# A change to a kernel

A Trainium2 kernel in raw Bass. Each change is traced through the code before it is run; then its result is given, and at the end why.

## The inputs

From the reference program:

~~~python
D_MODEL = 1024
BATCH = 1
SEQ = 512
DEPTH = 2
CHUNK = 64
HEAD_DIM = 64
ROPE_THETA = 10000.0
EPS = 1e-6
NEG_INF = -1e30
A_Q_HEADS = 8
A_KV_HEADS = 2
A_WINDOW = 128
A_WIN_CHUNKS = A_WINDOW // CHUNK
B_HEADS = 8
B_PREV_CHUNKS = 8
B_MAX_REL = 128
C_HEADS = 8
C_V_DIM = 2 * HEAD_DIM
Q_BLOCK = 128
A_Q = A_Q_HEADS * HEAD_DIM
A_KV = A_KV_HEADS * HEAD_DIM
A_W = A_Q
B_W = B_HEADS * HEAD_DIM
EVEN_IN = A_Q + 2 * A_KV + A_W + 4 * B_W
EVEN_MIX = A_W + B_W
C_QK = C_HEADS * 2 * HEAD_DIM
C_W = C_HEADS * C_V_DIM
ODD_IN = 2 * C_QK + 2 * C_W
N_EVEN = (DEPTH + 1) // 2
N_ODD = DEPTH // 2
EVEN_SIZES = (A_Q, A_KV, A_KV, A_W, B_W, B_W, B_W, B_W)
N_A_LAYERS = DEPTH // 2
N_B_LAYERS = DEPTH - N_A_LAYERS
DN_ALPHA = (2 * DEPTH) ** 0.25
DN_BETA = (8 * DEPTH) ** -0.25
SSD_EXPAND = 2
SSD_D_INNER = SSD_EXPAND * D_MODEL
SSD_HEAD_DIM = 64
SSD_N_HEADS = SSD_D_INNER // SSD_HEAD_DIM
SSD_N_GROUPS = 8
SSD_HEADS_PER_GROUP = SSD_N_HEADS // SSD_N_GROUPS
SSD_D_STATE = 128
def setup_inputs(seed=0):
    out = dict(first_inputs(seed))
    for name, value in second_inputs(seed + 1).items():
        if name != "x":
            out[name + "_2"] = value
    return out
def setup_inputs(seed=0):
    import zlib
    import numpy as np
    out = dict(_drawn_inputs(seed))
    spreads = {}
    factors = {'ev_norm': 8.0,
     'ev_a_q_norm': 8.0,
     'ev_a_k_norm': 8.0,
     'ev_a_sinks': 8.0,
     'ev_b_q_norm': 8.0,
     'ev_b_k_norm': 8.0,
     'od_norm': 3.398,
     'od_q_norm': 6.374,
     'od_k_norm': 6.62,
     'od_lambda_k1': 3.255,
     'od_lambda_k2': 5.13,
     'od_subln': 7.354,
     'ssd_conv_b_2': 50.256,
     'ssd_D_2': 27.32,
     'ssd_norm_g_2': 25.755,
     'kv_norm_g_2': 8.0,
     'kv_up_k_2': 2.795,
     'q_norm_g_2': 8.0,
     'ffn_conv_b_2': 6.657}
    for name, (base, spread) in spreads.items():
        noise = np.random.default_rng([zlib.crc32(name.encode()), seed]).standard_normal(out[name].shape)
        drawn = base * np.exp(spread * noise) if base else spread * noise
        out[name] = __import__('jax').numpy.asarray(drawn.astype(out[name].dtype))
    for name, factor in factors.items():
        out[name] = (out[name] * factor).astype(out[name].dtype)
    return out
~~~

## The kernel

This version passes the check below. Parts that the changes do not touch are left out, as marked.

~~~python
import math
from contextlib import ExitStack
from dataclasses import dataclass, field
import concourse.bass as bass
from concourse import mybir
import numpy as np
F32 = mybir.dt.float32
F32R = mybir.dt.float32r
I32 = mybir.dt.int32
ACT = mybir.ActivationFunctionType
ALU = mybir.AluOpType
AX = mybir.AxisListType
# ... lines 13 to 39 left out
def cols(ap, k, n=128):
    return ap[:, k * n:(k + 1) * n]
def blocks(ap, n):
    return ap.rearrange("p (a b) -> p a b", b=n)
STEPS = {
    "pe": ("mm", "mm_half", "mm_tok", "ones", "blk", "score", "flip", "pv", "feat", "va_t", "dt_t", "cumsum",
           "bc_t", "x_t", "cb", "u_mm", "cum_t", "cum_b", "y_mm"),
    "act": ("w_hi", "table", "sq", "ln", "rs", "split_hi", "gate", "va_in", "qsq", "exp", "sink", "flip_a",
            "sub_sq", "lam_e", "conv0", "z_in", "xsilu", "zsilu", "bt", "u_in", "cc_e", "sg_e", "dt_in", "dt_abs",
            "dt_e", "dt_ln", "a_exp", "ct_hi", "sel", "wend_e", "gsq", "gln", "grs", "msq", "ln_out", "ln_hi", "csq",
            "f0", "fsilu", "sine", "lat", "q_in", "v_a", "head_hi", "gate_in", "gate_s"),
    "dve": ("nrm", "split_lo", "v_in", "va_out", "bias_s", "bias_m", "neg_sink", "neg_g", "qk_n", "rope_add",
            "mask", "add_b", "mn", "sink_mn", "flip_d", "sink_x", "sums", "rec", "o_n", "y_g", "res_add", "acc",
            "lam_m", "lam_r", "lam_d", "lam_o", "sub_g", "sub_e", "sub_a", "rec2", "mix_c", "mix_d", "tap", "xs",
# ... lines 54 to 64 left out
LENGTHS = {"mm": 681, "mm_half": 362, "mm_tok": 681, "ones": 857, "blk": 857, "turn0": 2000, "turn1": 2000, "cumsum": 960, "bc_t": 330, "dt_t": 270,
           "cb": 896, "cum_b": 240, "cum_t": 900, "sel": 210, "y_mm": 1750, "w_hi": 1048, "table": 1283, "conv0": 778, "f0": 778, "ln": 680,
           "exp": 0, "lam_e": 204, "sub_sq": 570, "sink": 283, "ln_out": 803, "dt_abs": 309, "dt_e": 309,
           "dt_ln": 309, "a_exp": 213, "wend_e": 311, "bt": 480, "nrm": 747, "qk_n": 750, "tap": 749, "ftap": 749,
           "y_d": 746, "gnrm": 746, "mask": 112, "bias_s": 285, "bias_m": 112, "neg_sink": 101, "neg_g": 101,
           "sink_mn": 159, "sink_x": 159, "sums": 168, "rec": 177, "rec2": 152, "mix_c": 160, "sub_e": 160,
           "sub_a": 160, "lam_m": 216, "lam_r": 220, "lam_d": 160, "lam_o": 154, "sub_g": 142, "xs": 418, "seg": 343,
# ... lines 72 to 77 left out
        self.ap, self.freed, self.idle = ap, [], True
class Use:
    def __init__(self, slot):
        self.slot, self.ap, self.freed, self.ready = slot, slot.ap, slot.freed, []
        slot.freed, slot.idle = [], False
    def release(self, *ends):
        self.slot.freed, self.slot.idle = list(ends), True
class Shared:
    def __init__(self, use):
        self.use, self.ap, self.left, self.ends = use, use.ap, 2, []
    def release(self, *ends):
        self.ends += ends
        self.left -= 1
        if not self.left:
            self.use.release(*self.ends)
# ... lines 93 to 97 left out
def ring(aps, freed=()):
    out = Ring([Slot(a) for a in aps])
    for s in out.slots:
        s.freed = list(freed)
# ... lines 102 to 131 left out
class Plan:
    def __init__(self, mem, T, weights):
# ... lines 134 to 141 left out
        self.ends = {}
# ... lines 143 to 145 left out
        self.at, self.ob = Ring(slots[3:6]), Ring(slots[6:8])
        self.pj3, self.ob3 = Ring(slots[0:3]), Ring(slots[5:8])
        self.tmp, self.long = ring(mem["tmp"]), ring(mem["long"])
# ... lines 149 to 174 left out
    def length(self, kind, o):
# ... lines 176 to 190 left out
        if kind in ("mn", "flip_d", "add_b", "mix_d", "head_lo", "down_lo"):
# ... lines 192 to 201 left out
        self.ends[step] = t + (PE_DEEP if name == "pe" else DMA_DEEP + 750 * (kind[:4] == "w_in") if kind in DMA else 0)
# ... lines 203 to 207 left out
    def start(self, rank, gen, last=False):
        task = Task(rank, gen, last)
        at = next((i for i, t in enumerate(self.tasks) if t.rank > rank), len(self.tasks))
        self.tasks.insert(at, task)
        try:
            self.forward(task)
        except StopIteration:
            self.tasks.remove(task)
    def run(self, *gens):
        for rank, gen in gens:
            self.start(rank, gen)
        while any(not (t.last and gens) for t in self.tasks):
            best, at = None, 0.0
            moved = False
            for task in list(self.tasks):
                while callable(task.step) and task.step():
# ... lines 224 to 247 left out
    def taken(self, ring):
        while not ring.free():
            yield ring.free
        return self.take(ring)
# ... lines 252 to 292 left out
    def weight(self, src):
        n = self.ask(src)
        while self.nsplit <= n:
            yield lambda: self.nsplit > n
        return self.w[n]
    def proj_g(self, x, srcs):
        u = Unit((yield from self.taken(self.pj)))
        k0, total = 0, sum(s.shape[1] for s in srcs)
        for src in srcs:
            w = yield from self.weight(src)
            for k in range(src.shape[1]):
                kk = k0 + k
                while x.t[kk] is None:
# ... lines 306 to 310 left out
    def proj_wide_g(self, x, srcs, banks=None):
# ... lines 312 to 314 left out
        for part in range(len(parts)):
            for i, s in enumerate(srcs):
# ... lines 317 to 319 left out
                for k in range(k0, k0 + s[part].shape[1]):
                    while x.t[k] is None:
# ... lines 322 to 328 left out
        while len(at) < len(srcs) or min(at) < total:
            while due() is None and not more():
# ... lines 331 to 342 left out
    def proj_border_g(self, x, srcs, done):
# ... lines 344 to 350 left out
        while len(us) < len(ns) or any(a != [total, total] for a in at):
            while more():
                us.append(Unit(self.take(banks)))
                at.append([0, 0])
            while due() is None and not more():
# ... lines 356 to 380 left out
    def proj_tok_g(self, x, srcs, us):
        k0, total = 0, sum(s.shape[1] for s in srcs)
        for src in srcs:
            w = yield from self.weight(src)
            n = src.shape[2]
            for k in range(src.shape[1]):
                kk = k0 + k
                while x.t[kk] is None:
# ... lines 389 to 393 left out
    def split_g(self, src, hi, lo, ready, freed, n=512):
# ... lines 395 to 399 left out
    def rms_g(self, bank, summed, srcs, toks, gain, x, freed, i=None):
# ... lines 401 to 403 left out
        l = yield from self.taken(self.tmp)
# ... lines 405 to 407 left out
        vs, ends = [], []
        for k in range(len(srcs) + 2):
            if k < len(srcs):
                v = yield from self.taken(self.tmp)
# ... lines 412 to 420 left out
    def halves_g(self, src, ready, dst, parts, freed=()):
        his, ends = [], []
# ... lines 423 to 426 left out
        dst.ready = ends
# ... lines 428 to 436 left out
        his, twice, ends = [], [], []
# ... lines 438 to 443 left out
        dst.ready = his + twice + ends
# ... lines 445 to 448 left out
    def qk_prep_g(self, u, gain, rope, key, pool, done):
        s = yield from self.taken(self.tmp)
        a = yield ("qsq", s, u)
        st = yield from self.taken(self.aux)
        r = yield from self.taken(self.tmp)
# ... lines 454 to 457 left out
        g = yield from self.taken(self.tmp)
# ... lines 459 to 461 left out
        g.ready = [b]
# ... lines 463 to 467 left out
    def rope_g(self, g):
        x = yield from self.taken(self.tmp)
        dst = yield from self.taken(self.tmp)
# ... lines 471 to 478 left out
        dst.ready = [b3]
        self.rope_used = [b1, b2]
        return dst
    def flip_g(self, blocks, n, ready, pts):
        pt = yield from self.taken(pts)
# ... lines 484 to 486 left out
        pt.ready = [(yield (on, pt, tb, t, 128 * n))]
        tb.release(pt.ready[0])
        return pt, t
class LayerNorm:
    def __init__(self, P, gain, bias, x=None):
        self.P, self.res, self.gain, self.bias, self.x = P, P.mem["res"], gain, bias, x
        self.kept = [[] for _ in range(8)]
        self.tok, self.c, self.after, self.squares, self.acc, self.freed = {}, {}, {}, [], None, None
    def center(self, k):
        P, x = self.P, self.res[:, k, :]
        self.c[k] = yield ("cen", x, self.pivot.ap, self.pivot.ready, self.tok[k], list(self.after.get(k, [])), 512)
        self.p_used.append(self.c[k])
        s = yield from P.taken(P.tmp)
        s.ready = [(yield ("csq", s.ap, s.freed, x, self.c[k], 512))]
        self.after[k] = list(s.ready)
        self.squares.append(s)
        if k == 5:
            self.shift = yield from P.taken(P.tmp)
# ... lines 505 to 520 left out
    def add(self, k, tok):
        P, res = self.P, self.res
        self.tok[k] = tok
        if k == 1:
            self.first = yield from P.taken(P.tmp)
# ... lines 526 to 541 left out
    def whole(self, k0):
        P = self.P
# ... lines 544 to 548 left out
        for k in range(k0, 8):
            self.s.append(Shared((yield from P.taken(P.tmp))))
        self.d = Shared((yield from P.taken(P.tmp)))
        self.pivot_t = self.p_used[:1]
    def half(self, i, toks):
        P, res, cs = self.P, self.res, HALF[i]
        part = lambda b: b.ap[:, cs]
        acc, shift, pivot, d = part(self.acc), part(self.shift), part(self.pivot), part(self.d)
        acc_t, shift_t, c, after = list(self.acc_t), list(self.shift_t), dict(self.c), {}
        used = list(self.p_used)
        for k in range(self.k0, 8):
            while toks[k] is None:
# ... lines 561 to 606 left out
class SquareNorm:
    def __init__(self, P, gain, x):
        self.P, self.res, self.gain, self.x, self.acc, self.freed = P, P.mem["res"], gain, x, None, None
        self.toks = [None] * 8
    def add(self, k, tok):
        P = self.P
        self.toks[k] = tok
        s = yield from P.taken(P.tmp)
        s.ready = [(yield ("sq", s.ap, s.freed, self.res[:, k, :], tok, 512))]
# ... lines 616 to 621 left out
    def whole(self, k0):
        self.k0, self.acc_t, self.acc, self.s = k0, self.acc.ready, Shared(self.acc), []
        for k in range(k0, 8):
            self.s.append(Shared((yield from self.P.taken(self.P.tmp))))
    def half(self, i, toks):
        P, cs = self.P, HALF[i]
        part = lambda b: b.ap[:, cs]
        acc, acc_t, done = part(self.acc), self.acc_t, list(self.toks)
        for k in range(self.k0, 8):
            while toks[k] is None:
# ... lines 632 to 637 left out
        bank = yield from P.taken(Ring([P.slots[3 + i]]))
# ... lines 639 to 641 left out
class Splits:
    def __init__(self, P, x, freed):
        self.P, self.res, self.x, self.freed = P, P.mem["res"], x, freed
# ... lines 645 to 650 left out
    def half(self, i, toks):
        x, cs = self.x, HALF[i]
        for k in range(self.k0, 8):
            while toks[k] is None:
# ... lines 655 to 657 left out
def outputs(P, y, srcs, evac, norm, third=lambda: [], wide=3, halves=1, begin=None):
    k0 = 8 - halves
    toks, parts = [None] * k0, ([None] * 8, [None] * 8)
    both = [[] for _ in range(halves)]
    def follow():
        for k in range(k0):
            while toks[k] is None:
# ... lines 665 to 681 left out
        norm.freed = P.fence()
# ... lines 683 to 688 left out
    yield from P.proj_halves_g(y, [srcs(j) for j in range(k0, 8)], lambda i, j, u: P.start(2, post_half(i, j, u)))
    return toks + both
@dataclass
class Tile:
    s: object
    p: object
    mn: object
    sm: object
# ... lines 697 to 699 left out
        self.P, self.sg, self.over = P, sg, over
# ... lines 701 to 719 left out
class Halves:
    def __init__(self, P, n):
        self.P, self.n, self.small = P, n, n <= 256
    def banks(self):
        P, n = self.P, self.n
# ... lines 725 to 727 left out
        else:
            while not P.sb.free(2):
# ... lines 730 to 733 left out
    def probs(self, pr):
# ... lines 735 to 737 left out
        else:
            while not pr.free(2):
# ... lines 740 to 744 left out
def even_layer(P, norm):
# ... lines 746 to 750 left out
        P.zeroed = [P.put("zero", z) for z in (l0[64:128, :], l1[0:64, :])]
# ... lines 752 to 754 left out
    def first_norm(i):
        cs = HALF[i]
        ss = []
        for k in range(8):
            s = yield from P.taken(P.tmp)
# ... lines 760 to 767 left out
        bank = yield from P.taken(P.aux)
# ... lines 769 to 787 left out
    def prep(fb, j, gain, rope, key, pool):
        u = yield from P.proj_g(x, [w[j]])
        while None in gates.t[0:4] or len(tgain) < 2:
# ... lines 791 to 793 left out
    def va_post(u):
        vf = yield from P.taken(P.tmp)
        t = yield ("va_in", vf, u)
        u.bank.release(t)
        bank = yield from P.taken(P.aux)
# ... lines 799 to 807 left out
        yield from P.proj_border_g(x, [w[j] for j in range(3)], lambda j, u: P.start(4, gates.first(j, u)))
# ... lines 809 to 829 left out
    def finish(fb, ob, mn, sm, ends):
        if fb < 4:
            sx = yield from P.taken(rl)
            t = yield ("sink_x", sx, mn.ap, negsink(fb), ends + [tneg])
            t = yield ("sink", sx.ap, t)
            t = yield ("sums", sm.ap, sx.ap, [t] + ends)
            sx.release(t)
            ends = ends + [t]
        t = yield ("rec", sm.ap, ends)
        o = yield from P.taken(P.tmp)
        t = yield ("o_n", o, ob, 64, sm.ap, ends + [t])
        mn.release(t)
        sm.release(t)
        f = yield ("feat", ob, o, t)
        o.release(f)
        while gates.t[fb] is None:
            yield lambda: gates.t[fb] is not None
        v = yield from P.taken(P.tmp)
        e = yield ("y_g", v, ob, None, gates.sg[:, fb, :], f, gates.t[fb])
        ob.release(e)
        yt[fb] = yield from P.split_g(v.ap, yH[:, fb, :], yL[:, fb, :], [e], [])
        v.release(yt[fb])
    def back(fb, i, kb0, halves, tiles, ob, mn, sm, ends):
        nb = halves.n // 128
        for hs in ([(0, 1)] if halves.small else [(0,), (1,)]):
            pt, t = yield from P.flip_g([cols(halves.p[hh], b) for hh in hs for b in range(nb)], nb * len(hs),
                                        [tiles[hh].expd for hh in hs], pts)
            if hs[-1]:
                for u in halves.p_uses:
                    u.release(t, *([] if halves.small else [t0]))
            t0 = t
            for at, hh in enumerate(hs):
                vs = [va[:, kb0 + b, hh * 64:hh * 64 + 64] if fb < 4 else
                      vb[:, kb0 + b, (2 * fb - 8 + hh) * 64:(2 * fb - 7 + hh) * 64] for b in range(nb)]
                t = yield ("pv", ob, (2 * i + hh) * 64, 64, [pt.ready, tv],
                           [cols(pt.ap, at * nb + b) for b in range(nb)], vs)
                ends.append(t)
            pt.release(t)
        if len(ends) == 16:
            P.start(2, finish(fb, ob, mn, sm, ends))
    def attend():
        while len(tv) < 5 or len(tb) < 8:
            yield lambda: len(tv) == 5 and len(tb) == 8
        for fb in range(8):
            kb = 0 if fb < 4 else fb
            while "q" not in got.get(fb, ()) or "k" not in got.get(kb, ()):
# ... lines 876 to 878 left out
            mn, sm = (yield from P.taken(rl)), (yield from P.taken(rl))
            ends = []
            for i in range(4):
# ... lines 882 to 893 left out
                if i == 3 and fb == 7:
                    scored.append(t)
                if fb < 4:
                    t = [(yield ("mask", g.s[0:64, :, n - 64:n], t))]
                    if i > 0:
                        t = [(yield ("mask", g.s[64:128, :, 0:64], t))]
                else:
                    w0 = 128 if i == 0 else 256
                    t = [(yield ("add_b", g.s[:, :, n - w0:n], bt[:, 2 * fb - 8:2 * fb - 6, 256 - w0:256], t, tb,
                                 2 * w0))]
                t = yield ("mn", mn.ap[:, 2 * i:2 * i + 2], g.s, t, mn.freed, 2 * n)
                if fb < 4:
                    t = yield ("sink_mn", mn.ap[:, 2 * i:2 * i + 2], negsink(fb), [t, tneg])
                yield from g.probs(pr)
                tiles = []
                for hh in range(2):
                    j = 2 * i + hh
                    e = yield ("exp", g.p[hh], g.s[:, hh, :], mn.ap[:, j:j + 1], sm.ap[:, j:j + 1], t,
                               [g.freed(g.p_uses), sm.freed], n)
                    tiles.append(Tile(g.s, g.p[hh], mn, sm, e))
                    ends.append(e)
                for u in g.uses:
                    u.release(*(a.expd for a in tiles))
                P.start(1, back(fb, i, kb0, g, tiles, ob, mn, sm, ends))
    y = Acts(yH, yL, 8)
    yt = y.t
    evac = lambda j, u, cs: ("res_add", res[:, j, cs], u, cs, [P.xload[0][j], P.xload[1][j]])
    rt, scored = [], []
    third = lambda: P.sb.slots[1:2] if scored else []
    P.run((1, attend()), (2, first_norm(0)), (3, first_norm(1)), (6, bias()), (8, stream()))
    return rt
def odd_layer(P, x, rt, parts, freed, over):
    mem, T = P.mem, P.T
    res, H, L = mem["res"], mem["xh"], mem["xl"]
    yH, yL = mem["yh"], mem["yl"]
    w = T["o_fm"]
    gates = Gates(P, mem["o_sg"], over)
    v = mem["o_v"]
    tv = []
    lam = mem["lam"]
    tl = []
    for j in range(2):
        lq, lk = (mem["lqk"][:, 128 * j + o:128 * j + o + 64] for o in (0, 64))
        t = P.put("lam_m", lq, lk, P.lload)
        t = P.put("lam_r", lam[:, j:j + 1], lq, t)
        tl.append(P.put("lam_e", lam[:, j:j + 1], t))
    t = P.put("lam_d", lam, tl)
    tlam = P.put("lam_o", lam, t)
    tsub = P.put("sub_g", P.V("subln"), P.pload)
    tgain = P.put("neg_g", P.V("od_qn"), P.pload)
    qs, ks, rl, rs, pr, pts = (ring(mem[n], over) for n in ("qz", "kz", "small", "r8", "o_pr", "o_pt"))
    got = {}
    def prep(h, j, gain, key, pool):
        u = yield from P.proj_g(x, [w[j]])
        while None in gates.t[0:4]:
            yield lambda: None not in gates.t[0:4]
        P.start(4, P.qk_prep_g(u, (P.V(gain), tgain), True, key, pool,
                               lambda dst: got.setdefault(h, {}).__setitem__(key, dst)))
        return u
    def v_post(b, half, u):
        t = yield ("v_in", v[:, b, half * 512:(half + 1) * 512], u, over)
        u.bank.release(t)
        tv.append(t)
    def stream():
        yield from P.proj_border_g(x, [w[j] for j in range(3)], lambda j, u: P.start(4, gates.first(j, u)))
        P.start(4, gates.first(3, (yield from P.proj_g(x, [w[3]]))))
        yield from prep(0, 8, "od_qn", "q", qs)
        yield from prep(0, 16, "od_kn", "k", ks)
        for half in range(2):
            us = []
            for r in (P.at, P.at, P.at, P.ob):
                us.append(Unit((yield from P.taken(r))))
            yield from P.proj_tok_g(x, [T["o_v"][half, j] for j in range(4)], us)
            for b in range(4):
                P.start(5, v_post(b, half, us[b]))
        for h in range(1, 8):
            yield from prep(h, 8 + h, "od_qn", "q", qs)
            u = yield from prep(h, 16 + h, "od_kn", "k", ks)
            for j in gates.beside.get(h, ()):
                u = yield from P.proj_g(x, [w[j]])
# ... lines 974 to 989 stand in the diff
        o = yield from P.taken(P.tmp)
        t2 = yield ("o_n", o, ob, 128, rr.ap[:, 4:8], [t, ends, to])
        rr.release(t2)
        f = yield ("feat", ob, o, [t2, ends])
        o.release(f)
        while gates.t[h] is None:
            yield lambda: gates.t[h] is not None
        z = yield from P.taken(P.tmp)
        e = yield ("y_g", z, ob, P.V("subln"), gates.sg[:, h, :], f, [gates.t[h], tsub])
# ... lines 999 to 1014 stand in the diff
        for h in range(8):
            while len(got.get(h, ())) < 2:
                yield lambda: len(got.get(h, ())) == 2
# ... lines 1018 to 1024 stand in the diff
                yield from g.banks()
                t = []
                for a in range(2):
                    t.append((yield ("score", g.s[:, a, :], [(q.ap[a], k.ap[a]), (q.ap[a], k.ap[2 + a])], i, 0,
                                     g.freed(g.uses), [q.ready, k.ready, P.zeroed], n)))
                if i == 3:
                    q.release(*t)
                    k.release(*t)
                if i == 3 and h == 7:
                    scored.append(t)
                t = yield ("mask", g.s[0:64, :, n - 64:n], t)
# ... lines 1036 to 1053 stand in the diff
    scored = []
    third = lambda: P.sb.slots[1:2] if scored else []
    P.run((1, attend()), (8, stream()))
@dataclass
class Group:
    xs: object
    z: object
    x_t: list
    z_t: list
    gate_t: list
def ssd(P, x, norm, over):
    mem, T = P.mem, P.T
    res, H, L = mem["res"], mem["xh"], mem["xl"]
    yH, yL = mem["sy_h"], mem["sy_l"]
    pj2, P.pj = P.pj, P.pj3
    tmps = P.tmp
    spare = tmps.slots[2:]
    P.tmp = Ring(tmps.slots[0:2])
    old = [over] + [s.freed for s in spare]
    dt, dta, cum, wend = (mem["dts"][:, j, :, :] for j in range(4))
    dec = {}
    def steps(u):
        s0, s1 = (yield from P.taken(P.tmp)), (yield from P.taken(P.tmp))
        t = yield ("dt_in", s1, u)
        u.bank.release(t)
        bank = yield from P.taken(P.at)
        t = yield ("dt_t", bank, s1, t)
        t = yield ("dt_b", s0, bank, t)
        bank.release(t)
        a = yield ("dt_abs", s1.ap[:, 0:128], s0.ap[:, 0:128], t)
        a = yield ("dt_e", s1.ap[:, 0:128], -1.0, a)
        a = yield ("dt_ln", s1.ap[:, 0:128], a)
        dec["dt"] = tdt = yield ("dt_o", dt, s0, s1, a, old)
        s0.release(tdt)
        s1.release(tdt)
        a = yield ("a_exp", P.B("alog", 0, 32), P.later)
        dec["dta"] = yield ("dta", dta, dt, a, tdt)
        yield from decay()
    def decay():
        cb = yield from P.taken(P.at)
        t = yield ("cumsum", cb, dta, dec["dta"])
        dec["cum"] = yield ("cum_n", cum, cb, t)
        ctb = yield from P.taken(P.at)
        t = yield ("cum_t", ctb, dta, dec["dta"])
        ct = mem["s_ct"]
        t = yield ("ct_hi", ct[0:32, :], ctb.ap[0:32, :], t, P.rope_used)
        t = yield ("ct_lo", ct[32:64, :], ctb.ap[0:32, :], ct[0:32, :], t)
        ctb.release(t)
        dec["ct"] = [t, (yield ("sel", mem["s_sel"][0:64, :], P.c(C_SEL, 32)[0:64, :], P.rope_used))]
        t2 = yield ("wend_a", wend, cb, cum, dec["cum"])
        cb.release(t2)
        t3 = yield ("wend_e", wend, t2)
        dec["wend"] = yield ("wend_m", wend, dt, t3)
    xr, zr = ring(mem["s_xbc"], old), ring(mem["s_z"], old)
    one = {n: ring([mem[n]], old) for n in ("s_bt", "s_xdt", "s_xw", "s_st", "s_u")}
    one["s_cbm"] = ring([blocks(spare[0].ap, 128)], old)
    seg, ec = ring([s.ap for s in spare[1:4]], old), ring([s.ap for s in spare[4:7]], old)
    got = {}
    normed = []
    def conv(G, j, ch, u):
        v = G.xs.ap[:, j, :]
        t = yield ("conv0", v, u, P.V("cb", ch), P.V("cw", 3 * 32 + ch), G.xs.freed)
        for tap in (2, 1, 0):
            t = yield ("tap", v, u, P.V("cw", tap * 32 + ch), 3 - tap, t)
        u.bank.release(t)
        G.x_t[j] = t
    def z_in(G, j, u):
        G.z_t[j] = yield ("z_in", G.z.ap[:, j, :], u, G.z.freed)
        u.bank.release(G.z_t[j])
    def zsilu(G):
        G.gate_t += [P.put("zsilu", G.z.ap[:, j, :], G.z_t[j]) for j in range(2)]
    def last_gates():
        while 7 not in got or None in got[7].z_t:
            yield lambda: 7 in got and None not in got[7].z_t
        P.put("table", "silu_and_others", [])
        zsilu(got[7])
        P.put("table", "natural_log_exp_and_others", [])
    def scan(g):
        G = got[g]
        xs, X = G.xs, G.xs.ap
        while None in G.x_t or "wend" not in dec or (g and None in got[g - 1].z_t):
# ... lines 1135 to 1174 left out
        y2, ends, yb, pair = [None] * 2, [], [None] * 2, ([], [])
        state = {"heads": 0}
        def head(hh):
# ... lines 1178 to 1190 left out
            s1 = yield ("seg_m", sg, cbm, a2, cbm_t)
            s2 = yield ("cc_m", cc, X, a1, ti, x_t)
            pair[j].append((hh, sg, cc, [xdt_t, s1], [ti, s2]))
            if hh % 2:
                while len(pair[j]) < 2 or state["heads"] < hh - 1:
# ... lines 1196 to 1213 left out
                while len(G.gate_t) < 2:
# ... lines 1215 to 1221 left out
        for hh in range(4):
            while len(normed) < g - 1 or state["heads"] < hh - 2:
                yield lambda: len(normed) >= g - 1 and state["heads"] >= hh - 2
            P.start(1, head(hh))
        while state["heads"] < 4:
            yield lambda: state["heads"] == 4
        if g == 7:
            for s in spare:
                s.freed, s.idle = [state["end"]], True
            P.tmp = tmps
            P.start(7, restore(state["end"]))
    def group_norm(g, y2):
        ss = []
        for j in range(2):
            sq = yield from P.taken(P.tmp)
# ... lines 1237 to 1240 left out
        bank = yield from P.taken(P.at)
        t = yield ("ones", bank.ap, bank.freed, ss[0].ap, [t], True, True, 512)
        ss[0].release(t)
        r = yield from P.taken(P.tmp)
# ... lines 1245 to 1247 left out
        ends = []
# ... lines 1249 to 1258 left out
    def scans():
        for g in range(8):
            while g not in got:
# ... lines 1262 to 1288 left out
    def begin():
        while len(x8) < 8:
            yield lambda: len(x8) == 8
    P.run((1, scans()), (3, last_gates()), (8, stream()))
    P.pj = pj2
def ffn(P, layer, x, kept, norm, over):
# ... lines 1295 to 1298 left out
    pj2, P.pj = P.pj, Ring([P.slots[i] for i in (0, 1, 7, 3)])
    at, halves, gated = y.t, {}, []
    wc = lambda tap, c: P.V("fw", (layer * 3 + tap) * 44 + c)
    def post(c, u):
        j = c % 22
        a = yield from P.taken(P.tmp)
# ... lines 1305 to 1315 left out
        a.ready = [t]
# ... lines 1317 to 1334 left out
        yield from outputs(P, y, down, evac, norm, wide=1)
    evac = lambda j, u, cs: ("res_al", res[:, j, cs], u, cs, [kept[j], x.t[j]])
    P.run((8, stream()))
    P.pj = pj2
def rotation(P):
    ti, tp, tf = (yield from P.taken(P.tmp)), (yield from P.taken(P.tmp)), (yield from P.taken(P.tmp))
# ... lines 1341 to 1365 left out
    P.rope_ready = [t1, t2]
def mla(P, x, kept, norm, over):
# ... lines 1368 to 1375 left out
        dst.ready = [(yield ("lat", dst, u, over))]
        u.bank.release(*dst.ready)
    def latent(us, gain, c, freed):
        bank = yield from P.taken(P.aux)
        for k, u in enumerate(us):
            while not u.ready:
                yield lambda: u.ready
            s = yield from P.taken(P.tmp)
# ... lines 1384 to 1386 left out
        yield from P.rms_g(bank, t, [u.ap for u in us], [u.ready for u in us], lambda k: P.V(gain, k), c, freed)
# ... lines 1388 to 1400 left out
    kr.freed = [over]
# ... lines 1402 to 1404 left out
    def k_turn():
        while not g.ready:
# ... lines 1407 to 1420 left out
        q.ready = [t]
        u.bank.release(t)
        got["q"][h] = q
    def r_post(h, u):
        c = yield from P.taken(P.tmp)
        c.ready = [(yield ("q_in", c, u, -scale))]
# ... lines 1427 to 1461 left out
    def finish(h, ob, mn, sm, to):
        r = yield ("rec", sm.ap[:, 0:4], to)
        o = yield from P.taken(P.tmp)
        t = yield ("o_n", o, ob, 128, sm.ap[:, 0:4], to + [r])
        mn.release(t)
        sm.release(t)
        f = yield ("feat", ob, o, t)
        o.release(f)
        yt[h] = yield from P.split_g(ob.ap, yH[:, h, :], yL[:, h, :], [f], rotdone)
        ob.release(yt[h])
    def back(h, i, p, n, e, ob, mn, sm, to):
        nb = n // 128
        pt, t = yield from P.flip_g([cols(p.ap, b) for b in range(nb)], nb, e, rings["m_pt"])
        p.release(t)
        t = yield ("pv", ob, i * 128, 128, [pt.ready, tv], [cols(pt.ap, b) for b in range(nb)],
                   [v[:, b, h * 128:(h + 1) * 128] for b in range(nb)])
        pt.release(t)
        to.append(t)
        if len(to) == 4:
            P.start(2, finish(h, ob, mn, sm, to))
    def attend():
        for h in range(8):
            while h not in got["q"] or h not in got["k"] or h // 2 not in got["r"] or "kr" not in got or len(tv) < 8:
# ... lines 1485 to 1489 left out
            mn, sm = (yield from P.taken(rings["small"])), (yield from P.taken(rings["small"]))
            to = []
            for i in range(4):
# ... lines 1493 to 1505 left out
                t = yield ("mn", mn.ap[:, i:i + 1], S, t, mn.freed, n)
                p = yield from P.taken(rings["m_p"])
                e = yield ("exp", p.ap[:, 0:n], S, mn.ap[:, i:i + 1], sm.ap[:, i:i + 1], t, [p.freed, sm.freed], n)
                s.release(e)
                P.start(1, back(h, i, p, n, e, ob, mn, sm, to))
# ... lines 1511 to 1518 left out
    P = Plan(mem, T, weights)
    P.pload = [P.put("const_in"), P.put("vec_in")]
    P.xload = ([], [])
# ... lines 1522 to 1529 left out
    P.later = [P.put("bro_in"), P.put("table_in")]
    P.rope_ready = P.later
    P.lload = [P.put("lqk_in")]
    P.bload = [P.put("bias_in"), P.later]
# ... lines 1534 to 1537 left out
    x2, freed = acts(), []
# ... lines 1539 to 1554 left out
        self.e, self.P, self.S, self.seen = e, P, S, {}
# ... lines 1556 to 1567 left out
def pe_program(e, P, S):
    pe = Lane(e, P, S)
    ident, ones = P.c(C_ID), P.c(C_ONE)
    for kind, o in P.steps["pe"]:
        if kind == "mm":
            u, w, k, x, kk, first, last = o
            hi, lo = cols(P.mem["wh"][w.m % NWR], k), cols(P.mem["wl"][w.m % NWR], k)
# ... lines 1575 to 1582 left out
        elif kind == "mm_half":
            u, w, k, x, kk, i, first, last = o
            hi, lo = cols(P.mem["wh"][w.m % NWR], k), cols(P.mem["wl"][w.m % NWR], k)
# ... lines 1586 to 1595 left out
        elif kind == "mm_tok":
            u, w, k, n, x, kk, b, first, last = o
            hi, lo = cols(P.mem["wh"][w.m % NWR], k, n), cols(P.mem["wl"][w.m % NWR], k, n)
# ... lines 1599 to 1613 left out
        elif kind == "blk":
            st, s, squared = o
            pe.freed(st)
            pe.wait_ge(squared)
# ... lines 1618 to 1626 left out
        elif kind == "flip":
# ... lines 1628 to 1630 left out
            for k, part in enumerate(parts):
                t = e.transpose(cols(tb.ap, k), part, ident)
            t.then_inc(S["flip"], 1)
        elif kind == "pv":
# ... lines 1635 to 1637 left out
            for j, (pt, v) in enumerate(zip(pts, vs)):
                t = e.matmul(ob.ap[:, c:c + n], pt, v, start=(j == 0), stop=(j == len(vs) - 1),
                             skip_group_check=True)
            t.then_inc(S["pv"], 1)
        elif kind == "feat":
            fb, ot, normed = o
            pe.wait_ge(normed)
            for i in range(4):
                t = e.transpose(cols(fb.ap, i), cols(ot.ap, i), ident)
            t.then_inc(S["feat"], 1)
        elif kind == "va_t":
# ... lines 1649 to 1651 left out
            for i in range(4):
                t = e.transpose(cols(bank.ap, i), cols(vf.ap, i), ident)
            t.then_inc(S["va_t"], 1)
        elif kind == "dt_t":
            bank, s1, ready = o
            pe.freed(bank)
            pe.wait_ge(ready)
            for i in range(4):
                t = e.transpose(bank.ap[:, i * 32:(i + 1) * 32], s1.ap[0:32, i * 128:(i + 1) * 128],
# ... lines 1661 to 1669 left out
        elif kind == "bc_t":
# ... lines 1671 to 1673 left out
            for c in range(3):
                t = e.transpose(cols(tb.ap, c), cols(X[:, 2, :], c), ident)
            t.then_inc(S["bc_t"], 1)
        elif kind == "x_t":
# ... lines 1678 to 1680 left out
            for c in range(4):
                t = e.transpose(cols(tb.ap, c), cols(X[:, j, :], c), ident)
            t.then_inc(S["x_t"], 1)
        elif kind == "cb":
# ... lines 1685 to 1687 left out
            for c in range(4):
                t = e.matmul(cols(bank.ap, c), cols(X[:, 2, :], c), cols(X[:, 3, :], c), start=True, stop=True,
                             skip_group_check=True)
            t.then_inc(S["cb"], 1)
        elif kind == "u_mm":
# ... lines 1693 to 1696 left out
            for c in range(c0, c0 + nch):
                t = e.matmul(ub.ap[:, (c - c0) * 256:(c - c0 + 1) * 256], cols(bt.ap, c), xw.ap[:, c, :],
# ... lines 1699 to 1713 left out
        elif kind == "y_mm":
# ... lines 1715 to 1718 left out
            for c in range(4):
                for hh, sg, cc, _, _ in heads:
                    out = yb.ap[64 * (hh % 2):64 * (hh % 2) + 64, c * 128:(c + 1) * 128]
                    t = e.matmul(out, xdt.ap[:, c, hh * 64:(hh + 1) * 64], cols(sg.ap, c), start=True, stop=(c == 0),
                                 skip_group_check=True)
                for hh, sg, cc, _, st_ready in heads if c else ():
                    pe.wait_ge(st_ready)
                    out = yb.ap[64 * (hh % 2):64 * (hh % 2) + 64, c * 128:(c + 1) * 128]
                    t = e.matmul(out, st.ap[:, (c - 1) * 256 + hh * 64:(c - 1) * 256 + (hh + 1) * 64], cols(cc.ap, c),
                                 start=False, stop=True, skip_group_check=True)
            t.then_inc(S["y_mm"], 1)
def act_program(e, P, S):
# ... lines 1731 to 1733 left out
    for kind, o in P.steps["act"]:
# ... lines 1735 to 1787 left out
        elif kind == "flip_a":
            pt, tb, flipped, n = o
            act.wait_ge(flipped)
            act.freed(pt)
            e.activation(pt.ap[:, 0:n], tb.ap[:, 0:n], ACT.Copy).then_inc(S["flip_a"], 1)
        elif kind == "sub_sq":
# ... lines 1794 to 1797 left out
            e.activation(junk, src, ACT.Square, accum_out=out).then_inc(S["sub_sq"], 1)
# ... lines 1799 to 1807 left out
        elif kind == "lam_e":
            lam, ready = o
            act.wait_ge(ready)
            e.activation(lam, lam, ACT.Exp).then_inc(S["lam_e"], 1)
# ... lines 1812 to 1849 left out
        elif kind == "dt_in":
            s1, u = o
            act.wait_ge(u.done)
            act.freed(s1)
            e.activation(s1.ap, u.bank.ap, ACT.Copy).then_inc(S["dt_in"], 1)
# ... lines 1855 to 1950 left out
def dve_program(e, P, S):
    dve = Lane(e, P, S)
    for kind, o in P.steps["dve"]:
# ... lines 1954 to 2009 left out
        elif kind == "mn":
# ... lines 2011 to 2013 left out
            e.tensor_reduce(least, s, AX.X, ALU.min).then_inc(S["mn"], 1)
# ... lines 2015 to 2025 left out
        elif kind == "flip_d":
            pt, tb, flipped, n = o
            dve.wait_ge(flipped)
            dve.freed(pt)
            e.tensor_copy(pt.ap[:, 0:n], tb.ap[:, 0:n]).then_inc(S["flip_d"], 1)
# ... lines 2031 to 2058 left out
        elif kind == "acc":
            acc, s, acc_ready, squared, n = o
            dve.wait_ge(acc_ready)
            dve.wait_ge(squared)
# ... lines 2063 to 2071 left out
        elif kind == "lam_d":
            lam, ready = o
            dve.wait_ge(ready)
            e.tensor_tensor(lam[:, 2:3], lam[:, 1:2], lam[:, 0:1], ALU.subtract).then_inc(S["lam_d"], 1)
        elif kind == "lam_o":
            lam, ready = o
            dve.wait_ge(ready)
            e.tensor_scalar(lam[:, 3:4], lam[:, 2:3], -LAMBDA_INIT, None, ALU.add).then_inc(S["lam_o"], 1)
# ... lines 2080 to 2083 left out
        elif kind == "sub_e":
            out, total, eps, ready = o
            dve.wait_ge(ready)
            e.scalar_tensor_tensor(out, total, eps, total, ALU.mult, ALU.mult).then_inc(S["sub_e"], 1)
        elif kind == "sub_a":
            out, squares, ready = o
            dve.wait_ge(ready)
            e.tensor_tensor(out, out, squares, ALU.add).then_inc(S["sub_a"], 1)
        elif kind == "rec2":
            out, total, summed = o
            dve.wait_ge(summed)
            e.reciprocal(out, total).then_inc(S["rec2"], 1)
        elif kind == "mix_c":
            c, total, lam, inverted = o
            dve.wait_ge(inverted)
            e.scalar_tensor_tensor(c, total, c, lam[:, 3:4], ALU.mult, ALU.mult).then_inc(S["mix_c"], 1)
        elif kind == "mix_d":
            p, p2, c, ready, n = o
            dve.wait_ge(ready)
            e.scalar_tensor_tensor(p, p2, c, p, ALU.mult, ALU.add).then_inc(S["mix_d"], 1)
# ... lines 2104 to 2122 left out
        elif kind == "seg":
# ... lines 2124 to 2127 left out
            e.tensor_scalar(cols(sg.ap, c), cols(bank.ap, c), cum, 0.0, ALU.add, ALU.min).then_inc(S["seg"], 1)
# ... lines 2129 to 2180 left out
        elif kind == "dt_o":
            dt, s0, s1, ready, freed = o
            dve.wait_ge(ready)
            dve.wait_ge(freed)
            e.scalar_tensor_tensor(dt.rearrange("p a b -> p (a b)"), s0.ap[:, 0:128], 0.0, s1.ap[:, 0:128], ALU.max,
# ... lines 2186 to 2220 left out
        elif kind == "var":
            d, sq, squared, summed, n = o
            dve.wait_ge(squared)
# ... lines 2224 to 2351 left out
def build(nc, T, out):
    with ExitStack() as ctx:
        sem = lambda n: ctx.enter_context(nc.semaphore(n))
        S = {kind: sem("s_" + kind) for kind in ENGINE if kind != "table"}
        mem = {}
        ps = ctx.enter_context(nc.psum_tensor("ps", [128, 8, 512], F32))
# ... lines 2358 to 2392 left out
        mem["lam"] = at("lam", o + 256, [128, 4])
# ... lines 2394 to 2402 left out
        mem["tmp"] = [at(f"tmp{i}", TMP + 2 * K * (i + 2), [128, 512]) for i in range(nt - 2)]
# ... lines 2404 to 2441 left out
        P = order(mem, T, order(mem, T, []).seen)
        P.out = out
# ... lines 2444 to 2552 left out
~~~

## The check

Each version is built for the chip and then run in the instruction-level simulator with its race detector on. The run must end, and the outputs must be finite and agree with the reference within bounds. A version can fail by a data race, a semaphore race, a deadlock, NaN or inf, wrong values, a read of memory that it has not written, or a refusal by the build. The simulator fills memory that was never written with NaN and refuses most reads of bytes that still belong to an earlier tile.

## Change 1, to the kernel above

~~~diff
--- before.py
+++ after.py
@@ -974,16 +974,12 @@
                 P.start(5, gates.bring(j, u))
         freed.append(u.done)
         yield from outputs(P, y, lambda j: [T["o_out"][j]], evac, parts, third)
-    def finish(h, ob, mn, sm, rr, to):
-        ends = []
-        j = yield from P.taken(P.tmp)
-        for i in range(4):
-            ends.append((yield ("sub_sq", cols(j.ap, i), ob.ap[:, i * 128:(i + 1) * 128], rr.ap[:, i:i + 1], to,
-                                rr.freed, j.freed)))
-        j.release(*ends)
+    def finish(h, ob, mn, sm, rr, to, ends):
         s1 = sm.ap.rearrange("p (i a) -> p i a", a=2)[:, :, 0]
-        t = yield ("sub_e", rr.ap[:, 4:8], s1, 128 * 1e-6, ends)
-        t = yield ("sub_a", rr.ap[:, 4:8], rr.ap[:, 0:4], t)
+        t = yield ("sub_e", rr.ap[:, 4:8], s1, 128 * 1e-6, [to, rr.freed])
+        while len(ends) < 4:
+            yield lambda: len(ends) == 4
+        t = yield ("sub_a", rr.ap[:, 4:8], rr.ap[:, 0:4], [t] + ends)
         sm.release(t)
         mn.release(t)
         t, a = yield from P.rstd_g(rr.ap[:, 4:8], rr.ap[:, 4:8], 1.0 / 128, 0.0, t, [])
@@ -999,16 +995,17 @@
         ob.release(e)
         yt[h] = yield from P.split_g(z.ap, yH[:, h, :], yL[:, h, :], [e], over)
         z.release(yt[h])
-    def back(h, i, g, ready, ob, mn, sm, rr, to):
+    def back(h, i, g, ready, ob, mn, sm, rr, to, ends):
         nb = i + 1
         pt, t = yield from P.flip_g([cols(g.p[0], b) for b in range(nb)], nb, ready, pts)
         g.p_uses[0].release(t)
         t = yield ("pv", ob, i * 128, 128, [pt.ready, tv], [cols(pt.ap, b) for b in range(nb)],
                    [v[:, b, h * 128:(h + 1) * 128] for b in range(nb)])
-        pt.release(t)
         to.append(t)
         if len(to) == 4:
-            P.start(2, finish(h, ob, mn, sm, rr, to))
+            P.start(2, finish(h, ob, mn, sm, rr, to, ends))
+        ends.append((yield ("sub_sq", cols(pt.ap, 0), cols(ob.ap, i), rr.ap[:, i:i + 1], t, rr.freed, [])))
+        pt.release(ends[-1])
     def attend():
         while len(tv) < 8:
             yield lambda: len(tv) == 8
@@ -1018,7 +1015,7 @@
             q, k = got[h]["q"], got[h]["k"]
             ob = yield from P.taken(P.ob)
             mn, sm, rr = (yield from P.taken(rl)), (yield from P.taken(rl)), (yield from P.taken(rs))
-            to = []
+            to, squared = [], []
             for i in range(4):
                 n = (i + 1) * 128
                 g = Halves(P, n)
@@ -1036,18 +1033,19 @@
                 t = yield ("mn", mn.ap[:, 2 * i:2 * i + 2], g.s, t, mn.freed, 2 * n)
                 yield from g.probs(pr)
                 ex = []
-                for a in range(2):
+                for a in (1, 0):
                     j = 2 * i + a
                     ex.append((yield ("exp", g.p[a], g.s[:, a, :], mn.ap[:, j:j + 1], sm.ap[:, j:j + 1], t,
                                       [g.freed(g.p_uses), sm.freed], n)))
                 for u in g.uses:
                     u.release(*ex)
-                r = yield ("rec2", mn.ap[:, 2 * i:2 * i + 1], sm.ap[:, 2 * i + 1:2 * i + 2], ex)
-                c = yield ("mix_c", mn.ap[:, 2 * i:2 * i + 1], sm.ap[:, 2 * i:2 * i + 1], lam, [r, tlam])
-                d = yield ("mix_d", g.p[0], g.p[1], mn.ap[:, 2 * i:2 * i + 1], [c] + ex, n)
+                f = mn.ap[:, 2 * i + 1:2 * i + 2]
+                r = yield ("rec2", f, sm.ap[:, 2 * i + 1:2 * i + 2], ex[0:1])
+                c = yield ("mix_c", f, sm.ap[:, 2 * i:2 * i + 1], lam, [r, tlam] + ex)
+                d = yield ("mix_d", g.p[0], g.p[1], f, [c] + ex, n)
                 if not g.small:
                     g.p_uses[1].release(d)
-                P.start(1, back(h, i, g, d, ob, mn, sm, rr, to))
+                P.start(1, back(h, i, g, d, ob, mn, sm, rr, to, squared))
     y = Acts(yH, yL, 8)
     yt = y.t
     evac = lambda j, u, cs: ("res_add", res[:, j, cs], u, cs, rt[j])
~~~

### Trace

1. The diff, hunk by hunk.
   - `finish`: drops the `tmp` slot `j` and the four `sub_sq` steps. `sub_e` now waits on `[to, rr.freed]`, and `sub_a` waits on `[t] + ends`. It touches `rr` columns 0:8 and `sm`.
   - `back`: after each `pv` it emits a `sub_sq` that reads `cols(ob.ap, i)` (PSUM), writes junk to `cols(pt.ap, 0)` and accumulates into `rr` column `i`. `pt` is released by `sub_sq`, and `finish` is started before that `sub_sq`.
   - `attend`: a new list `squared`, one per head.
   - The `exp` loop runs a = 1, then 0. The factor column moves from `mn` 2i to 2i+1, and `rec2` waits on `ex[0:1]` only.

2. Does `rec2` overwrite a column that an exp still reads?
   - For i = 0, `for a in (1, 0)` makes `ex[0]` the exp with a = 1. Its bias is `mn` column 1 and its accumulator is `sm` column 1.
   - `rec2` reads `sm` column 1 and writes `mn` column 1 after `ex[0:1]`. The other exp reads `mn` column 0, which nothing overwrites now.
   - For i = 3 the columns are 6 and 7, with the same split. The next i's `mn` step writes `2*i:2*i+2`, a disjoint pair.
   - The old order (0, 1) would have made `ex[0]` the wrong exp. The reversed loop closes the question.

3. Are the values and waits of `mix_c` and `mix_d` intact?
   - `mix_c` computes `total * c * lam[:, 3:4]` with `total` = `sm` column 2i, and it waits on `[r, tlam] + ex`, so the a = 0 accumulator is finished.
   - `mix_d` uses `f` with `[c] + ex`, and both probability tiles are complete. The result is the same p0 + p1·f as before. No fault here.

4. Does `sub_e` lose a wait with the removed block?
   - Formerly `ends` carried `to` and `rr.freed`. Now `[to, rr.freed]` is passed directly.
   - `finish` starts at `len(to) == 4`, so four `pv` tokens are present. Each `pv` follows a flip, which follows `mix_d` and its exps, so all four `s1` columns are written.
   - `rr.freed` orders the write of `rr[4:8]` after the slot's previous `o_n`. A DVE write of columns 4:8 beside ACT writes of 0:4 touches different bytes.

5. Can `finish` run with fewer than four squares, or wait for ever?
   - For i = 3 `P.start(2, finish(...))` comes first and yields `sub_e`. It then tests `len(ends) < 4` and yields a callable until the list has four.
   - `back` then emits its `sub_sq` and appends it. That step needs only `t`, which is already emitted, and `rr.freed`.
   - `finish` and all four `back` tasks share one list per head, so `[t] + ends` holds four tokens. Later, `feat` waits on `[t2, ends]` before overwriting `ob`. No cycle appears.

6. Is the junk write to `pt` safe?
   - The writers of `pt` are `flip_a` or `flip_d`, and its reader is `pv`. `sub_sq` waits on `t`, the `pv` token, so the transposed probabilities have been consumed.
   - `pt.release(ends[-1])` makes the next flip wait for `sub_sq`, which also covers the `pv`.
   - Column block 0 is 128 wide, matching the 128 columns read. ACT already writes `pt` in `flip_a`, so the operand is reachable by that engine. The empty `[]` stands for the junk's old `freed`, which is covered by `t`.

7. Who else uses the bank of `ob` when `sub_sq` runs?
   - `ob` is one slot from `P.ob`. The PSUM tensor is `[128, 8, 512]` F32, so 512 columns × 4 bytes = 2048 bytes, one bank.
   - `pv` for i writes `ob.ap[:, i*128 : i*128+128]`: bytes 0–511, 512–1023, 1024–1535 and 1536–2047. All lie in the same bank, on all four quadrants.
   - Formerly each `sub_sq` waited on `to`, the four `pv` tokens, so PE had finished with the bank. Now `sub_sq` 0 waits on `pv` 0 alone.

8. Does anything order `pv` 1 against `sub_sq` 0?
   - `pv` 1 waits on `[pt.ready, tv]`, that is the flip of tile 1 and the V copies. Neither names `sub_sq` 0.
   - The flip of tile 1 depends on `mix_d` 1 and so on the exps of i = 1. These do not depend on `pv` 0 or `sub_sq` 0, so they can be ahead of `sub_sq` 0 in ACT's queue.
   - A wait could come through `pt` if `o_pt` had one slot, since its flip would then wait for `sub_sq` 0. The ring's size is in left-out lines. With two or more slots, flip 1 can take another slot.
   - A flip on ACT issued after `sub_sq` 0 would order the pair by ACT's FIFO, whereas `flip_d` runs on DVE. The choice `on` is left out.
   - The middle trip is alike: `pv` 2 writes bytes 1024–1535 while `sub_sq` 1 reads 512–1023. After the last trip no `pv` remains, and `feat` waits on `ends`.

9. Do disjoint columns save it?
   - The Trainium skill's PSUM page says a TensorE write and a ScalarE read on one bank and quadrant collide even at disjoint columns. Hardware does not arbitrate, and colliding readers mostly get wrong data.
   - The guard must therefore be per bank, and the removed `to` wait was that guard.
   - `start=True` of the next group clears written-bits but not data, so finished columns keep their values. The values alone would be right. The fault is the unordered bank access.

10. Weighing. The exp reorder, factor column, `rr` and `pt` reuse close on printed waits. The riskiest access is ACT reading `ob` after one `pv` while PE may write the next quarter of that bank. No printed line orders the two, though the unseen `o_pt` size and flip engine could. The forecast is a PSUM bank conflict, reported as a data race. A pass remains possible if those unseen parts serialize the pairs.

Verdict before the run: it fails with a data race (chance of passing: 36 in 100).

### Result

The version failed with a data race.

~~~text
PsumBankConflict: PSUM bank conflict (core 0): PE WRITE(ps) and the earlier Activation READ(ps) both use PSUM bank 6, partitions 0-31, and nothing orders them: the earlier instruction is Activation instruction #407 and engine PE is only synchronized with Activation instructions through #406.
Prior Instruction I-11685 : ACT Activation wait:S[s_pv]>=75 out=[dt.float32@o_pt1_116_set:[[512, 128], [1, 128]], dt.float32@r80_75_set+2:[[8, 128], [1, 1]]] in=[dt.float32@ps_set+3328:[[4096, 128], [1, 128]], 0, 1, 0] func=ActivationFunctionType.Square  update:S[s_sub_sq]++1
Current Instruction I-2650 :  PE Matmult wait:S[s_flip_d]>=35 out=[dt.float32@ps_set+3456:[[4096, 128], [1, 128]]] in=[dt.float32@o_v_122_set+256:[[4096, 128], [1, 128]], dt.float32@o_pt2_117_set:[[512, 128], [1, 128]]] start_tensor_calc=True stop_tensor_calc=False tile_size=(128, 128) tile_position=(0, 0) 
~~~

## Trying a fix

Step 8 found this fault. In bank 6, Activation #407 reads offset 3328, quarter i = 2; the PE Matmult writes 3456, quarter i = 3. Its wait on `s_flip_d` and slot `o_pt2` leave PE synchronized only through #406. Each `pv` needs the preceding `sub_sq` token.

~~~diff
--- before.py
+++ after.py
@@ -997,8 +997,10 @@
         z.release(yt[h])
     def back(h, i, g, ready, ob, mn, sm, rr, to, ends):
+        while len(ends) < i:
+            yield lambda: len(ends) >= i
         nb = i + 1
         pt, t = yield from P.flip_g([cols(g.p[0], b) for b in range(nb)], nb, ready, pts)
         g.p_uses[0].release(t)
-        t = yield ("pv", ob, i * 128, 128, [pt.ready, tv], [cols(pt.ap, b) for b in range(nb)],
+        t = yield ("pv", ob, i * 128, 128, [pt.ready, tv, ends[-1:]], [cols(pt.ap, b) for b in range(nb)],
                    [v[:, b, h * 128:(h + 1) * 128] for b in range(nb)])
         to.append(t)
~~~

Each `back` now waits until the previous square is emitted, and its `pv` waits for that token. The slice `ends[-1:]` is a copy, so later appends cannot create a circular wait. Waiting before `flip_g` holds no `pt`, so an earlier `back` can still take one. The remaining risk is the changed emission order, which may expose a race or a full ring in left-out lines. A pass is likely. Chance of passing: 86 in 100.

The patched version passed the check.

The pass confirms that ordering each `pv` after the preceding `sub_sq` is enough for the check; the patched version was not run on a chip. It cures the fault and keeps the early squares. A head's `pv` can no longer run beside its preceding square, which is the overlap that the bank rule forbids. The loop also holds back the emission of the flip. No run tested the loop's place before `flip_g` alone.

## Why change 1 failed

The deciding rule, that something must order two engines' accesses to one bank and quadrant, is in the message and in the Trainium skill's PSUM page. Before the change, every `sub_sq` waited on `to`, all four `pv` tokens. On a chip the page reports collisions at disjoint columns too, with mostly wrong data for the reader, so the squares could come out wrong if the two overlapped.

The trace in hindsight. Step 5 has a harmless miscount: `[t] + ends` holds five tokens, the four squares and the `sub_e` token `t`. Steps 7 to 9 decided the case. Step 8 left two doubts to lines not shown, the size of `o_pt` and the engine of the flip. The message settles both for the failing pair: separate tiles, and a flip on DVE. Step 8 ran i = 0 against 1 and sketched i = 1 against 2; the pair reported is i = 2 against 3 of head 2. Why no earlier pair was reported is not shown; likely other waits happened to order them. The patched version keeps the reversed exp loop and factor column that steps 2 and 3 closed.

To carry over. When a PSUM read is moved from after the last matmul into one bank to after each of them, check that the next matmul into that bank, on any quadrant that the read covers, is ordered after the read, by its own wait or through other waits, even where the columns are disjoint.
